# A change to a kernel

A Trainium2 kernel in raw Bass. Each change is traced through the code before it is run; then its result is given, and at the end why.

## The inputs

From the reference program:

~~~python
D_MODEL = 1024
BATCH = 1
SEQ = 256
DEPTH = 4
GRID_W = 64
CTX_LEN = 256
N_MIXERS = 3
N_A = (DEPTH + 2) // 3
N_B = (DEPTH + 1) // 3
N_C = DEPTH // 3
DA_HEADS = 8
DA_HEAD_DIM = D_MODEL // (2 * DA_HEADS)
Q_BLOCK = 128
RET_HEADS = 4
RET_QK_DIM = D_MODEL // RET_HEADS
RET_V_DIM = 2 * RET_QK_DIM
RET_CHUNK = 128
NA_HEADS = 16
NA_HEAD_DIM = D_MODEL // NA_HEADS
NA_KH = 8
NA_KW = 16
FFN_HIDDEN = -(-8 * D_MODEL // (3 * 256)) * 256
ROPE_BASE = 10000.0
EPS = 1e-6
F32 = jnp.float32
kernel_name = 'hybrid_diffattn_retention_natten_prefix_trunk'
_drawn_inputs = setup_inputs
def setup_inputs(seed: int = 0) -> dict:
    key = jax.random.key(seed)
    ks = jax.random.split(key, 24)
    D = D_MODEL
    def nrm(k, shape, s):
        return jax.random.normal(k, shape, F32) * s
    gamma0 = 1.0 - 2.0 ** (-5.0 - jnp.arange(RET_HEADS, dtype=F32))
    decay_base = jnp.log(gamma0) - jnp.log1p(-gamma0)
    ret_in_w = 2 * RET_HEADS * RET_QK_DIM + 2 * RET_HEADS * RET_V_DIM
    return {
        'x': nrm(ks[0], (BATCH, SEQ, D), 1.0),
        'c': nrm(ks[1], (BATCH, D), 1.0),
        'ctx': nrm(ks[2], (BATCH, CTX_LEN, D), 1.0),
        'c_ctx': nrm(ks[3], (D,), 1.0),
        'w_ada': nrm(ks[4], (DEPTH, D, 6 * D), 0.5 * D ** -0.5),
        'b_ada': nrm(ks[5], (DEPTH, 6 * D), 0.02),
        'norm_g': 1.0 + nrm(ks[6], (DEPTH, 2, D), 0.02),
        'ffn_in': nrm(ks[7], (DEPTH, D, 2 * FFN_HIDDEN), D ** -0.5),
        'ffn_out': nrm(ks[8], (DEPTH, FFN_HIDDEN, D), FFN_HIDDEN ** -0.5),
        'final_g': 1.0 + nrm(ks[9], (D,), 0.02),
        'da_w_qkv': nrm(ks[10], (N_A, D, 3 * D), D ** -0.5),
        'da_w_o': nrm(ks[11], (N_A, D, D), D ** -0.5),
        'da_lambda': nrm(ks[12], (N_A, 4, DA_HEAD_DIM), 0.1),
        'da_subln': 1.0 + nrm(ks[13], (N_A, 2 * DA_HEAD_DIM), 0.02),
        'ret_w_in': nrm(ks[14], (N_B, D, ret_in_w), D ** -0.5),
        'ret_w_o': nrm(ks[15], (N_B, RET_HEADS * RET_V_DIM, D), (RET_HEADS * RET_V_DIM) ** -0.5),
        'ret_decay': decay_base[None, None, :] + nrm(ks[16], (N_B, 2, RET_HEADS), 0.1),
        'na_w_qkv': nrm(ks[17], (N_C, D, 3 * D), D ** -0.5),
        'na_w_o': nrm(ks[18], (N_C, D, D), D ** -0.5),
        'na_rpb': nrm(ks[19], (N_C, NA_HEADS, 2 * NA_KH - 1, 2 * NA_KW - 1), 0.02),
    }
def setup_inputs(seed=0):
    import zlib
    import numpy as np
    out = dict(_drawn_inputs(seed))
    spreads = {}
    factors = {'norm_g': 3.697, 'final_g': 7.923, 'da_lambda': 4.369, 'da_subln': 7.722, 'na_rpb': 64.0}
    for name, (base, spread) in spreads.items():
        noise = np.random.default_rng([zlib.crc32(name.encode()), seed]).standard_normal(out[name].shape)
        drawn = base * np.exp(spread * noise) if base else spread * noise
        out[name] = __import__('jax').numpy.asarray(drawn.astype(out[name].dtype))
    for name, factor in factors.items():
        out[name] = (out[name] * factor).astype(out[name].dtype)
    return out
~~~

## The kernel

This version passes the check below. Parts that the changes do not touch are left out, as marked.

~~~python
import math
from contextlib import ExitStack
import numpy as np
import concourse.bass as bass
from concourse import mybir
F32 = mybir.dt.float32
F32R = mybir.dt.float32r
F16 = mybir.dt.float16
ALU = mybir.AluOpType
ACT = mybir.ActivationFunctionType
AX = mybir.AxisListType
P = 128
D = 1024
KT = D // P
SEQ = 256
# ... lines 16 to 18 left out
GRID_W = 64
ROWS = SEQ // GRID_W
HIDDEN = -(-8 * D // (3 * 256)) * 256
JT = HIDDEN // P
DA_HEADS = 8
DA_DIM = D // (2 * DA_HEADS)
# ... lines 25 to 32 left out
RPB_PAD = 2 * GRID_W - 1
MOD = 6 * KT
# ... lines 35 to 46 left out
ADA_TAIL = (1, 9)
ADA_PROJECT = (1, 1, 1, 1, 0, 0)
LOOPED = 4
ADA_TRIPS = ((10, 4), (1, 0))
# ... lines 51 to 56 stand in the diff
V_BANKS = ((0, 1, 2, 3), (6, 7, 4, 5))
LAST_O, LAST_MS = 4, 5
Q_AHEAD = 3
Q_BETWEEN = 2
COLS = (slice(0, SEQ), slice(SEQ, TOK))
MS_BANKS = ((3, 4), (7, 6))
KINDS = [li % 3 for li in range(DEPTH)]
MIXER_UNITS = {0: 4 * KT, 1: RET_HEADS * 12 + 2 * KT, 2: 4 * KT}
FFN_UNITS = 3 * JT
UNITS = sum(MIXER_UNITS[k] + FFN_UNITS for k in KINDS)
def shape_tables():
    t = np.arange(SEQ)
    rows, cols = (t // GRID_W).astype(np.float32), (t % GRID_W).astype(np.float32)
# ... lines 70 to 73 left out
    half = DA_DIM // 2
# ... lines 75 to 91 left out
class Links:
    def __init__(self, eng, sem):
        self.eng, self.sem, self.base, self.n = eng, sem, 0, 0
# ... lines 95 to 98 left out
    def loop(self, trips, per):
        return _LinkedLoop(self, trips, per)
class _LinkedLoop:
# ... lines 102 to 104 left out
        self.loop = links.eng.Fori(0, trips)
# ... lines 106 to 109 left out
    def __exit__(self, *error):
# ... lines 111 to 113 left out
        return self.loop.__exit__(*error)
class Layer:
    def __init__(self, sem, li, first_unit):
        self.li, self.kind, self.par = li, KINDS[li], li % 2
        self.n, self.nf = first_unit, first_unit + MIXER_UNITS[self.kind]
        self.zq = li < DEPTH - 1
        self.W = TOK if self.zq else SEQ
        self.na = self.kind == 2
        self.da = sum(k == 0 for k in KINDS[:li])
# ... lines 123 to 134 stand in the diff
        if self.kind == 1:
            self.darg_ready = sem(f"darg_ready_{li}")
            self.dexp_ready = sem(f"dexp_ready_{li}")
            self.rot_ready = sem(f"rot_ready_{li}")
# ... lines 139 to 144 left out
        else:
# ... lines 146 to 149 left out
            self.negmax = sem(f"negmax_{li}")
            self.e_ready = sem(f"e_ready_{li}")
            self.a_ready = sem(f"a_ready_{li}")
            self.t_done = sem(f"t_done_{li}")
# ... lines 154 to 159 stand in the diff
        self.u_lo_ready = sem(f"u_lo_ready_{li}")
        self.out_done = sem(f"out_done_{li}")
def ada_start(li):
    return ADA_MIXER if li == 0 else MOD * (li + 1)
# ... lines 164 to 167 left out
def out_bank(L, m):
    return ((7, 6) if L.zq else (6, 7))[m] if m < 2 else OUT_REST[m - 2]
# ... lines 170 to 175 left out
def trunk(nc, xT_in, cond_in, weights, ada_w, ada_b, gains, final_g, lam_in, subln_in, decay_in,
          rpb_in, da_rope_in, ret_rope_in, ret_exp_in, na_mask_in, ident_in, out, layers=DEPTH):
    with ExitStack() as ctx:
        def sb(name, shape, dt=F32, at=ctx):
            return at.enter_context(nc.sbuf_tensor(name, shape, dt))
        def sem(name):
            return ctx.enter_context(nc.semaphore(name))
        mod = sb("mod", [P, 2, MOD, 2])
        amp = sb("amp", [P, 2, 2, KT, 2])
# ... lines 185 to 200 left out
        w_hi = sb("w_hi", [P, RING, D], F32R)
        w_lo = sb("w_lo", [P, RING, D], F32R)
        xT = sb("xT", [P, KT, TOK])
        h_hi = sb("h_hi", [P, KT, TOK], F32R)
# ... lines 205 to 210 stand in the diff
        with ExitStack() as s:
            u_hi = sb("u_hi", [P, JT, TOK], F32R, s)
            u_lo = sb("u_lo", [P, JT, TOK], F32R, s)
            ada_raw = sb("ada_raw", [P, ADA_RING, D], F32, s)
        with ExitStack() as s:
            sb("before_cond", [P, 2 * JT - 4, TOK], F32, s)
# ... lines 217 to 223 left out
        with ExitStack() as s:
# ... lines 225 to 246 left out
            with ExitStack() as s2:
                sb("before_mask", [P, RPB_PAD], F32, s2)
                na_mask = sb("na_mask", [P, GRID_W], F32, s2)
                bias = sb("bias", [P, 2, 2, 2, SEQ], F32, s2)
# ... lines 251 to 274 left out
            decay = sb("decay", [P, 2, 2, SEQ], F32, s)
            darg = sb("darg", [P, 2, SEQ], F32, s)
        rpb_skew = nc.dram_tensor("rpb_skew", (NA_HEADS * 7, GRID_W, RPB_PAD), F32, kind="Internal").ap()
# ... lines 278 to 283 stand in the diff
        raw_loaded = [sem(f"raw_loaded{r}") for r in range(RING)]
        small_in, table_in = sem("small_in"), sem("table_in")
        x_loaded = [sem(f"x_loaded{i}") for i in range(2)]
        hi_ready, lo_ready, unit_used = sem("hi_ready"), sem("lo_ready"), sem("unit_used")
# ... lines 288 to 295 left out
        x_new, sq_ready = (sem("x_new"), sem("z_new")), (sem("x_sq_ready"), sem("z_sq_ready"))
        ssum_step = (sem("x_ssum_step"), sem("z_ssum_step"))
        ms_done, rstd_ready = (sem("x_ms_done"), sem("z_ms_done")), (sem("x_rstd_ready"), sem("z_rstd_ready"))
        norm_t, h_hi_ready = (sem("x_norm_t"), sem("z_norm_t")), (sem("x_h_hi_ready"), sem("z_h_hi_ready"))
        h_ready = (sem("x_h_ready"), sem("z_h_ready"))
# ... lines 301 to 306 left out
        for li in range(layers):
# ... lines 308 to 313 left out
        for L in plan:
            apart += [KT - L.first, 4 if L.zq else 0]
        def z_tiles(q):
            return sum(apart[:q])
# ... lines 318 to 332 left out
        def _(sp):
# ... lines 334 to 418 left out
            def bias_load(L, t, slot, reused):
                row = GRID_W * RPB_PAD
# ... lines 421 to 474 left out
        def _(pool):
# ... lines 476 to 479 left out
            with pool.Fori(0, (UN - KT) // RING) as i:
                for r in range(RING):
                    for j, part in enumerate(HALVES):
                        pool.wait_ge(hi_ready, i * (2 * RING) + (2 * KT + 2 * r + j + 1))
                        nc.gpsimd.tensor_tensor(out=w_lo[:, r, part], in0=w_raw[:, r, part], in1=w_hi[:, r, part],
                                                op=ALU.subtract).then_inc(lo_ready, 1)
        @block.tensor
        def _(pe):
            def mm(dst, lhsT, rhs, start, stop, **kw):
                return nc.tensor.matmul(dst, lhsT, rhs, start=start, stop=stop, **kw)
            def three(dst, stat, mov, start, stop, **kw):
                mm(dst, stat[0], mov[0], start, False, **kw)
                mm(dst, stat[0], mov[1], False, False, **kw)
                return mm(dst, stat[1], mov[0], False, stop, **kw)
            def weight(slot, a, b):
                r = slot % RING
                return w_hi[:, r, a:b], w_lo[:, r, a:b]
            def first(n):
                pe.wait_ge(lo_ready, n * 2 + 1)
            def take(n):
                pe.wait_ge(lo_ready, n * 2 + 2)
            def unit(n, slot, dst, src, W, k0=0, start=True, stop=True, tiles=range(KT), at=0):
                if tiles[0] < KT // 2:
                    first(n)
                for k in tiles:
                    if k == max(KT // 2, tiles[0]):
                        take(n)
                    last = three(dst[:, at:W], weight(slot, k * P, k * P + P),
                                 (src[0][:, k0 + k, at:W], src[1][:, k0 + k, at:W]),
                                 start and k == 0, stop and k == KT - 1)
                return last
            H = (h_hi, h_lo)
            def last_square_sum(q):
                pe.wait_ge(ssum_step[0], KT * (q + 1) - 1)
                b = bank[MS_BANKS[q % 2][0]][:, COLS[0]]
                mm(b, ones[:, :], ssum[:, COLS[0]], True, False)
                pe.wait_ge(sq_ready[0], KT * (q + 1))
                mm(b, ones[:, :], tmp[:, 1, COLS[0]], False, True).then_inc(ms_done[0], 1)
                pe.sem_inc(ssum_step[0], 1)
            def rows(slot, banks, c, tiles, q=None):
                for k in tiles:
                    if q is not None:
                        pe.wait_ge(h_ready[c], q * KT + k + 1)
                    for g, b in enumerate(banks):
# ... lines 524 to 543 stand in the diff
                rows(n, bank[0:2], 1, range(KT), q).then_inc(unit_used, 2)
                rows(n + 2, bank[2:4], 1, range(KT)).then_inc(unit_used, 2)
            def square_sum(q, c):
                pe.wait_ge(ssum_step[0], KT * (q + 1))
                if c and z_tiles(q + 1):
                    pe.wait_ge(ssum_step[1], z_tiles(q + 1))
                mm(bank[MS_BANKS[q % 2][c]][:, COLS[c]], ones[:, :], ssum[:, COLS[c]], True, True).then_inc(ms_done[c], 1)
            def value_blocks(L, slot, blocks, k, half=0):
# ... lines 552 to 557 left out
            def first_values(L):
# ... lines 559 to 576 left out
                for c in range(2):
                    pe.wait_ge(h_ready[c], KT)
# ... lines 579 to 597 left out
            def values(L, q):
                for s in range(4):
                    for k in (2 * s, 2 * s + 1):
# ... lines 601 to 604 left out
                        pe.wait_ge(h_ready[0], q * KT + k + 1)
# ... lines 606 to 622 left out
            def attention(L):
# ... lines 624 to 644 left out
                def weighted(t, dst):
                    pe.wait_ge(L.vst_ready, t + 1)
                    copies = 0
                    for j, kb in enumerate((2, 3, 0, 1)):
# ... lines 649 to 656 left out
                        for sub in range(subs):
                            lo, hi = (64 * sub, 64 * sub + 64) if L.na else (0, P)
# ... lines 659 to 664 left out
                def score(j):
                    lo, hi = 64 * (j % 2), 64 * (j % 2) + 64
# ... lines 667 to 674 left out
                def score_pairs():
                    for j in (0, 2, 4):
                        for qb in ((j // 2,) if j < 4 else (2, 3)):
                            for part, (q, k) in enumerate(((nq_hi, nk_hi), (nq_hi, nk_lo), (nq_lo, nk_hi))):
                                for sub in range(2):
                                    rows = slice(64 * sub, 64 * sub + 64)
# ... lines 681 to 701 left out
                def tile_da(t, slot, place):
# ... lines 703 to 728 left out
                    pe.wait_ge(L.qk_act, (t + 1) * (1 + L.zq))
# ... lines 730 to 753 left out
            def project(L, q, last_turn, last_weighted, last_mean_square):
                e0 = KT * q
                if L.kind != 1:
# ... lines 757 to 760 left out
                    if not L.na:
                        pe.wait_ge(L.ors_ready, KT - 1)
# ... lines 763 to 779 left out
                    for s in range(4, L.first):
                        part(s, range(KT)).then_inc(unit_used, 1)
                    for s in range(L.first, KT):
                        unit(n + s, n + s, bank[out_bank(L, s)], (y_hi, y_lo), SEQ).then_inc(L.half_done, 1)
                    for s in range(L.first, KT):
                        pe.wait_ge(x_new[0], e0 + s + 1)
                        if s == L.first:
                            unit(n + s, n + s, bank[out_bank(L, s)], (y_hi, y_lo), TOK, at=SEQ, tiles=range(KT // 2))
                            square_sum(q, 0)
# ... lines 789 to 796 stand in the diff
                    R = (ry_hi, ry_lo)
                    with pe.Fori(0, 3) as i:
                        for s in range(2):
                            pe.wait_ge(x_new[0], i * 2 + (e0 + s - 1))
                            u = 2 * s
                            pe.wait_ge(L.y_lo_ready, KT)
                            unit(i * 4 + (n + u), n + u, bank[s], R, L.W, stop=False).then_inc(unit_used, 1)
# ... lines 804 to 808 left out
                    for s in range(2):
                        unit(n + 2 * s, n + 2 * s, bank[4 + s], R, SEQ, stop=False)
                        unit(n + 2 * s + 1, n + 2 * s + 1, bank[4 + s], R, SEQ, KT, start=False).then_inc(L.half_done, 1)
                    for s in range(2):
                        pe.wait_ge(x_new[0], e0 + 7 + s)
                        if s == 0:
                            unit(n, n, bank[4], R, TOK, stop=False, at=SEQ, tiles=range(KT // 2))
                            square_sum(q, 0)
                        unit(n + 2 * s, n + 2 * s, bank[4 + s], R, TOK, stop=False, at=SEQ,
                             tiles=range(0 if s else KT // 2, KT)).then_inc(unit_used, 1)
                        unit(n + 2 * s + 1, n + 2 * s + 1, bank[4 + s], R, TOK, KT, start=False, at=SEQ)                            .then_inc(unit_used, 1)
            def retention(L, q):
                def head(h, opens):
                    def head_unit(u, b, **kw):
                        unit(h * 12 + (L.n + u), L.n + u, bank[b], H, TOK, **kw).then_inc(unit_used, 1)
# ... lines 824 to 830 stand in the diff
                        for u in range(2, 4):
                            pe.wait_ge(L.y_ready, h * ET + (u + 1))
                            head_unit(u, u)
                    for s in range(4):
                        for kk in range(2):
                            if kk == 0:
                                first(h * 12 + (L.n + 4 + s))
                            else:
                                take(h * 12 + (L.n + 4 + s))
# ... lines 840 to 866 left out
                    mm(bank[1][:, :], ones[:, :], ssum[:, :], True, True).then_inc(L.oms_done, 1)
                    unit(h * 12 + (L.n + 10), L.n + 10, bank[2], H, TOK, tiles=range(3, KT)).then_inc(unit_used, 1)
# ... lines 869 to 871 left out
                with pe.Fori(0, RET_HEADS - 1) as i:
                    head(i + 1, False)
            def ffn(L, q):
                n, li = L.nf, L.li
# ... lines 876 to 884 stand in the diff
                        pair(i * 4 + (n + 4 + 2 * s), n + 2 * s, bank[2 * s:2 * s + 2])
                n += 2 * JT
                lead = (JT // 2) % 4
                body = JT // 2 - lead
                def moving(t, k, a, b):
                    return t[:, bass.ds(k, 1), a:b].rearrange("p a n -> p (a n)")
                for half in range(2):
                    banks = bank[4 * half:4 * half + 4]
                    if half and ada:
                        pe.wait_ge(ada_done, MOD * (li + 2))
                    def step(n_at, slot, k_at, begin, signal):
# ... lines 896 to 901 left out
                        for j, (kk, m) in enumerate(pairs):
                            if kk and not any(kk for kk, _ in pairs[:j]):
                                take(n_at)
                            if begin and half == 0 and kk == 0 and m in (0, 2):
                                pe.wait_ge(L.u_free, JT + 1 + m // 2)
                            if m == 0:
                                pe.wait_ge(L.u_lo_ready, JT if half else k_at + (kk + 1))
# ... lines 909 to 914 left out
                    if half:
# ... lines 916 to 931 left out
                        for s in range(body, body + lead):
                            for m in range(4):
                                if s == body:
                                    pe.wait_ge(x_new[0], KT * (q + 1) + 5 + m)
# ... lines 936 to 965 left out
        def _(act):
# ... lines 967 to 969 left out
            def conv(c, i=0, stride=0):
# ... lines 971 to 976 left out
                for part in HALVES:
                    nc.scalar.activation(w_hi[:, r, part], w_raw[:, r, part], ACT.Copy).then_inc(hi_ready, 1)
# ... lines 979 to 987 left out
            def square(e, m, W, slot):
                act.wait_ge(x_new[0], e)
                src = xT[:, m, 0:W] if isinstance(m, int) else xT[:, bass.ds(m, 1), 0:W].rearrange("p a n -> p (a n)")
                nc.scalar.activation(tmp[:, slot, 0:W], src, ACT.Square).then_inc(sq_ready[0], 1)
            def stream_square(q, m, c):
                act.wait_ge(x_new[c], z_tiles(q + 1) - (KT - 1 - m) if c else KT * q + m + 1)
                nc.scalar.activation(tmp[:, m % 2, COLS[c]], xT[:, m, COLS[c]], ACT.Square).then_inc(sq_ready[c], 1)
            def rsqrt(W, src, count, ready, at=0):
                own(nc.scalar.activation(lnm[:, at:W], src, ACT.Ln, bias=eps_c[:, 0:1], scale=1.0 / count))
                nc.scalar.activation(rstd[:, at:W], lnm[:, at:W], ACT.Exp, scale=-0.5).then_inc(ready, 1)
# ... lines 998 to 1003 stand in the diff
                nc.scalar.activation(h_hi[:, m, COLS[c]], tmp[:, m % 2, COLS[c]], ACT.Identity,
                                     bias=mod[:, L.par, at, c:c + 1]).then_inc(h_hi_ready[c], 1)
            def context(q, L):
                root(q, 1)
                for m in range(KT):
                    high(q, L, m, 1)
# ... lines 1010 to 1067 left out
            def first_values(L):
                for m in range(KT):
# ... lines 1070 to 1074 left out
                    for c in range(2):
                        act.wait_ge(norm_t[c], m + 1)
                        nc.scalar.activation(h_full[:, m % 2, COLS[c]], tmp[:, m % 2, COLS[c]], ACT.Identity,
                                             bias=mod[:, 0, m, c:c + 1]).then_inc(h_full_ready[c], 1)
# ... lines 1079 to 1101 left out
            def attention(L):
                n = L.n + KT
                def exps(t, places):
                    for p in places:
# ... lines 1106 to 1114 left out
                        else:
                            for qb in range(2):
                                dst = (n_z if L.na else e_z)[:, sub, qb, :]
                                col = 4 * sub + 2 + qb
                                last = nc.scalar.activation(dst, bank[j][:, qb * CTX:qb * CTX + CTX], ACT.Exp,
                                                            bias=st[:, 0, col:col + 1],
# ... lines 1121 to 1143 left out
                def high(t, o_bank, ms_bank, between=None):
                    act.wait_ge(L.pv_done, t + 1)
                    o = bank[o_bank][:, 0:L.W]
                    y = y_hi[:, bass.ds(t, 1), 0:L.W].rearrange("p a n -> p (a n)")
                    if L.na:
                        nc.scalar.activation(y, o, ACT.Copy).then_inc(L.y_hi_ready, 1)
                    else:
                        nc.scalar.activation(tmp[:, 1, 0:L.W], o, ACT.Square).then_inc(L.osq_ready, 1)
                        act.wait_ge(L.oms_done, t + 1)
                        rsqrt(L.W, bank[ms_bank][:, 0:L.W], 2 * DA_DIM, L.ors_ready)
                        if between is not None:
                            between()
                        act.wait_ge(L.y_ready, t + 1)
                        nc.scalar.activation(y, tmp[:, 0, 0:L.W], ACT.Copy).then_inc(L.y_hi_ready, 1)
                def tile_na(t, c, i, place):
# ... lines 1159 to 1165 left out
                    nc.scalar.activation(nk_hi[:, :], bank[7][:, :], ACT.Copy).then_inc(L.qk_act, 1)
# ... lines 1167 to 1172 left out
                def tile_da(t, c, i, place):
# ... lines 1174 to 1183 left out
                    nc.scalar.activation(kT[:, SEQ:TOK], bank[7][:, SEQ:TOK], ACT.Copy).then_inc(L.qk_act, 1)
# ... lines 1185 to 1213 left out
                exps(KT - 1, range(1, L.banks))
                value_rows(KT - 1)
                turned(KT - 1)
                high(KT - 1, LAST_O, LAST_MS)
            def project(L, q):
                if L.kind != 1:
                    n = L.n + 3 * KT
# ... lines 1221 to 1231 stand in the diff
                            conv(n + AHEAD + m + lead)
                else:
                    n = L.n + 12 * RET_HEADS
                    with act.Fori(0, 3) as i:
# ... lines 1236 to 1239 left out
            def retention(L):
                def head(h, last):
# ... lines 1242 to 1247 left out
                    nc.scalar.activation(lnm[:, :].rearrange("p (a n) -> p a n", a=2), ret_exp[:, 3, :, :], ACT.Exp,
                                         scale=lg_cur[:, 1:2]).then_inc(L.dexp_ready, 1)
# ... lines 1250 to 1265 left out
                    for tb in range(4):
# ... lines 1267 to 1270 left out
                        nc.scalar.activation(rv_hi[:, tb, :], bank[4 + tb][:, :], ACT.Copy).then_inc(L.high_ready, 1)
                    hconv(7, 8)
                    for g in range(3):
                        act.wait_ge(L.sT_ready, h * 3 + (g + 1))
                        nc.scalar.activation(sT_hi[:, g, :], sT[:, g, :], ACT.Copy).then_inc(L.high_ready, 1)
                    def kept(k):
                        nc.scalar.activation(ry_hi[:, k, :], ry[:, k, :], ACT.Copy).then_inc(L.y_hi_ready, 1)
# ... lines 1278 to 1282 left out
                    for e in range(ET):
# ... lines 1284 to 1286 left out
                        nc.scalar.activation(tmp[:, e % 2, :], bank[4 + e][:, :], ACT.Square).then_inc(L.osq_ready, 1)
                    act.wait_ge(L.oms_done, h + 1)
                    rsqrt(TOK, bank[1][:, :], RET_V, L.ors_ready)
                    def gate(e):
                        if e == 0:
                            act.wait_ge(L.ors_ready, h + 2)
# ... lines 1293 to 1295 left out
                        nc.scalar.activation(gate_buf(e), bank[(3, 0, 2, 3)[e]][:, :], ACT.Silu).then_inc(L.silu_g, 1)
                    def high(e):
                        act.wait_ge(L.y_ready, h * ET + (ET + e + 1))
                        nc.scalar.activation(ry_hi[:, h * ET + e, :], tmp[:, e % 2, :], ACT.Copy).then_inc(L.y_hi_ready, 1)
# ... lines 1300 to 1320 left out
                with own.loop(RET_HEADS - 1, 1) as h:
                    head(h, False)
                head(RET_HEADS - 1, True)
            def ffn(L, e0):
                n, li = L.nf, L.li
                ada = li + 1 < layers
                if ada:
                    act.wait_ge(cond_loaded, 16 * (li + 2))
# ... lines 1329 to 1337 stand in the diff
                                             tmp[:, s, 0:L.W], ACT.Copy).then_inc(L.u_hi_ready, 1)
                        conv(n + AHEAD + 2 * s + 1, i, 4)
                n += 2 * JT
                log_exp_tables()
                convs(n + AHEAD, JT // 2)
                for m in range(4):
                    square(e0 + m + 1, m, L.W, m % 2)
                convs(n + JT // 2 + AHEAD, JT // 2 - 3)
# ... lines 1346 to 1362 left out
            act.sem_inc(hi_ready, 2 * KT)
# ... lines 1364 to 1366 left out
            for L in plan:
# ... lines 1368 to 1376 left out
                elif L.kind == 1:
# ... lines 1378 to 1380 left out
                    values(L)
                    attention(L)
                q = 2 * L.li + 1
# ... lines 1384 to 1391 stand in the diff
                    after_attention(q, L, L.nf)
                ffn(L, KT * (q + 1))
            root(NORMS, 0)
        @block.vector
        def _(dve):
            own = Links(dve, dve_own)
            V = nc.vector
            def row(t, m, W):
                return t[:, m, 0:W] if isinstance(m, int) else t[:, bass.ds(m, 1), 0:W].rearrange("p a n -> p (a n)")
# ... lines 1401 to 1459 left out
            def rest_products(count):
                for p in range(turn[0], turn[0] + count):
# ... lines 1462 to 1467 left out
                    row = (a - a0) % LOOPED
# ... lines 1469 to 1493 left out
            def residual(L, which, src, m, W):
                for c in range(W // SEQ):
                    last = stream_residual(L, which, src, m, c)
                last.then_inc(x_new[0], 1)
# ... lines 1498 to 1501 left out
            def add_square(e, slot, W, first=False):
                dve.wait_ge(sq_ready[0], e)
                if not first:
                    dve.wait_ge(ssum_step[0], e - 1)
                V.tensor_tensor(out=ssum[:, 0:W], in0=ssum[:, 0:W], in1=tmp[:, slot, 0:W], op=ALU.add)\
                    .then_inc(ssum_step[0], 1)
            def add_stream_square(q, m, c):
# ... lines 1509 to 1512 left out
                V.tensor_tensor(out=ssum[:, COLS[c]], in0=ssum[:, COLS[c]], in1=tmp[:, m % 2, COLS[c]], op=ALU.add)\
                    .then_inc(ssum_step[c], 1)
            def rooted(q, c):
                dve.wait_ge(rstd_ready[c], q + 1)
                own(V.memset(ssum[:, COLS[c]], 0.0))
            def scaled(q, L, m, c):
                if m >= 2:
                    dve.wait_ge(h_ready[c], q * KT + m - 1)
# ... lines 1521 to 1526 stand in the diff
                V.scalar_tensor_tensor(out=h_lo[:, m, COLS[c]], in0=tmp[:, m % 2, COLS[c]],
                                       scalar=mod[:, L.par, at, c:c + 1], in1=h_hi[:, m, COLS[c]].bitcast(F32),
                                       op0=ALU.add, op1=ALU.subtract).then_inc(h_ready[c], 1)
            def stream_norm(q, L, c):
                rooted(q, c)
                scaled(q, L, 0, c)
                for m in range(1, KT):
                    scaled(q, L, m, c)
                    low_part(q, L, m - 1, c)
                low_part(q, L, KT - 1, c)
            def after_feed_forward(q, P_, L, n):
                def x_residual(m):
                    dve.wait_ge(P_.out_done, 6 + m - 3)
                    stream_residual(P_, 5, bank[m], m, 0).then_inc(x_new[0], 1)
                def z_residual(m):
# ... lines 1542 to 1545 left out
                    stream_residual(P_, 5, bank[m], m, 1).then_inc(x_new[1], 1)
# ... lines 1547 to 1565 left out
            def after_attention(q, L):
                n = L.n + 3 * KT
                def x_residual(m):
                    dve.wait_ge(L.half_done, m - 4)
                    stream_residual(L, 2, bank[out_bank(L, m)], m, 0).then_inc(x_new[0], 1)
                def z_residual(m):
                    dve.wait_ge(unit_used, n + m + 1)
                    stream_residual(L, 2, bank[out_bank(L, m)], m, 1).then_inc(x_new[1], 1)
# ... lines 1574 to 1683 left out
            def attention(L, e0):
# ... lines 1685 to 1753 left out
                def tile_da(t, place, extra=(0, 0, 0)):
# ... lines 1755 to 1762 left out
                    dve.wait_ge(L.qk_act, t * (1 + L.zq) + (1 + L.zq))
# ... lines 1764 to 1797 left out
                low(KT - 1, LAST_O)
            def project(L, q):
                e0 = KT * q
                if L.kind != 1:
# ... lines 1802 to 1807 stand in the diff
                        if L.li == 0:
                            if m:
                                add_square(e0 + m, (m - 1) % 2, L.W)
                            rest_products(ADA_PROJECT[m + 1])
                        elif m < KT - 1:
                            add_square(e0 + m + 1, m % 2, L.W)
                    if L.li == 0:
                        add_square(e0 + L.first, (L.first - 1) % 2, L.W)
# ... lines 1816 to 1823 left out
            def retention(L):
                def head(h, last):
                    own(V.tensor_copy(lg_cur[:, :].unsqueeze(2), log_g[:, :, bass.ds(h, 1)]))
                    own(V.tensor_scalar(darg[:, :, :], ret_exp[:, 1, :, :], lg_cur[:, 1:2], None, ALU.mult))
                    V.scalar_tensor_tensor(out=darg[:, :, :], in0=ret_exp[:, 0, :, :], scalar=lg_cur[:, 0:1],
                                           in1=darg[:, :, :], op0=ALU.mult, op1=ALU.add).then_inc(L.darg_ready, 1)
# ... lines 1830 to 1832 left out
                    half = [tmp[:, j // 2, SEQ * (j % 2):SEQ * (j % 2) + SEQ] for j in range(4)]
                    def highs(count):
                        dve.wait_ge(L.high_ready, h * RET_HIGHS + count)
                    for x in range(2):
# ... lines 1837 to 1847 left out
                        V.tensor_tensor(out=rq_lo[:, pair, SEQ:TOK], in0=low_banks[:, pair, SEQ:TOK],
                                        in1=rq_hi[:, pair, SEQ:TOK].bitcast(F32), op=ALU.subtract).then_inc(L.low_ready, 1)
                    for x in range(2):
                        highs((4, 6)[x])
                        pair = slice(2 * x, 2 * x + 2)
                        V.tensor_tensor(out=rq_lo[:, pair, 0:SEQ], in0=rq[:, pair, 0:SEQ],
                                        in1=rq_hi[:, pair, 0:SEQ].bitcast(F32), op=ALU.subtract).then_inc(L.low_ready, 1)
                    for tb in range(4):
                        highs(7 + tb)
                        V.tensor_tensor(out=rv_lo[:, tb, :], in0=bank[4 + tb][:, :], in1=rv_hi[:, tb, :].bitcast(F32),
                                        op=ALU.subtract).then_inc(L.low_ready, 1)
# ... lines 1859 to 1865 left out
                    for g in range(3):
                        highs(11 + g)
                        V.tensor_tensor(out=sT_lo[:, g, :], in0=sT[:, g, :], in1=sT_hi[:, g, :].bitcast(F32),
                                        op=ALU.subtract).then_inc(L.low_ready, 1)
                    def kept(k):
                        dve.wait_ge(L.y_hi_ready, (k if k < KT else KT + RET_SPLIT.index(k)) + 1)
                        V.tensor_tensor(out=ry_lo[:, k, :], in0=ry[:, k, :], in1=ry_hi[:, k, :].bitcast(F32),
                                        op=ALU.subtract).then_inc(L.y_lo_ready, 1)
# ... lines 1874 to 1884 left out
                    def gated(e):
# ... lines 1886 to 1890 left out
                        V.tensor_tensor(out=tmp[:, e % 2, :] if last else row(ry, h * ET + e, TOK), in0=ssum[:, :],
                                        in1=gate_buf(e), op=ALU.mult).then_inc(L.y_ready, 1)
                    def low(e):
                        dve.wait_ge(L.y_hi_ready, KT + RET_SPLIT.index(h * ET + e) + 1)
                        V.tensor_tensor(out=ry_lo[:, h * ET + e, :], in0=tmp[:, e % 2, :],
                                        in1=ry_hi[:, h * ET + e, :].bitcast(F32), op=ALU.subtract).then_inc(L.y_lo_ready, 1)
# ... lines 1897 to 1918 left out
            def ffn(L, e0):
# ... lines 1920 to 1932 left out
                def hidden(i, j0, r0, per):
                    for s in range(2):
                        j = i * 2 + (j0 + s)
                        dve.wait_ge(L.silu_ready, j + 1)
                        V.tensor_tensor(out=tmp[:, s, 0:L.W], in0=bank[2 * s + 1][:, 0:L.W], in1=lnm[:, 0:L.W],
                                        op=ALU.mult).then_inc(L.u_free, 1)
                        if per and s == 0:
                            ada_units(i, r0, per, 0, per // 2)
                        dve.wait_ge(L.u_hi_ready, j + 1)
                        V.tensor_tensor(out=row(u_lo, j, L.W), in0=tmp[:, s, 0:L.W],
                                        in1=row(u_hi, j, L.W), op=ALU.subtract).then_inc(L.u_lo_ready, 1)
                        if per and s == 0:
                            ada_units(i, r0, per, per // 2, per // 2)
                if ada:
                    j0, r0 = 0, 0
                    for trips, per in ADA_TRIPS:
                        with own.loop(trips, per + 2 if per else 0) as i:
                            hidden(i, j0, r0, per)
                        j0 += 2 * trips
                        r0 += trips * per
                    for k in range(0, ada_last(li), LOOPED):
                        ada_units(0, r0, 0, k, LOOPED)
# ... lines 1955 to 1962 stand in the diff
                    for m in range(4):
                        if half:
                            dve.wait_ge(L.out_done, 6 + m + 1)
# ... lines 1966 to 1969 left out
                        residual(L, 5, bank[4 * half + m], 4 * half + m, L.W)
# ... lines 1971 to 1974 left out
            dve.sem_inc(x_new[0], KT)
            for L in plan:
                if L.kind == 1:
                    dve.sem_inc(L.y_ready, ET)
                    dve.sem_inc(L.ors_ready, 1)
            def constant_parts():
# ... lines 1981 to 1983 left out
                V.tensor_reduce(out=lam_sum[:, :, :], in_=lam_pr[:, :, :, :], axis=AX.X, op=ALU.add).then_inc(small_parts, 1)
# ... lines 1985 to 2001 left out
            for L in plan:
# ... lines 2003 to 2008 left out
                if L.kind == 1:
# ... lines 2010 to 2012 left out
                        values(L)
                    attention(L, 0)
                q = 2 * L.li + 1
# ... lines 2016 to 2022 stand in the diff
                    after_attention(q, L)
                ffn(L, KT * (q + 1))
            dve.wait_ge(rstd_ready[0], NORMS + 1)
            for m, count in OUT_PARTS:
                if layers == DEPTH:
                    V.tensor_tensor(out=xT[:, m:m + count, 0:SEQ], in0=xT[:, m:m + count, SEQ:TOK],
                                    in1=rstd[:, 0:SEQ].unsqueeze(1).to_broadcast([P, count, SEQ]), op=ALU.mult)\
# ... lines 2030 to 2039 left out
def _stream(inputs, layers):
    units = []
    seen = {0: 0, 1: 0, 2: 0}
    for li in range(layers):
        kind = KINDS[li]
        at = seen[kind]
# ... lines 2046 to 2088 left out
    W = SEQ if layers == DEPTH else TOK
# ... lines 2090 to 2094 left out
~~~

## The check

Each version is built for the chip and then run in the instruction-level simulator with its race detector on. The run must end, and the outputs must be finite and agree with the reference within bounds. A version can fail by a data race, a semaphore race, a deadlock, NaN or inf, wrong values, a read of memory that it has not written, or a refusal by the build. The simulator fills memory that was never written with NaN and refuses most reads of bytes that still belong to an earlier tile.

## Change 1, to the kernel above

~~~diff
--- before.py
+++ after.py
@@ -51,6 +51,7 @@
 RET_HIGHS, RET_LOWS = 13, 11
 RET_SPLIT = (8, 9, 12, 10, 11, 13, 14, 15)
 OUT_REST = (3, 0, 1, 2, 4, 5)
+WIDE = SEQ + 2
 OUT_AHEAD = 4
 OUT_PARTS = ((0, 4), (4, 2), (6, 2))
 HALVES = (slice(0, D // 2), slice(D // 2, D))
@@ -123,12 +124,14 @@
         self.banks = 6 if self.zq else 4
         self.groups = (3 if self.zq else 2) * (2 if self.na else 1)
         self.first = (5 if self.kind != 1 else 6) if self.zq else KT
-        self.half_done = sem(f"half_done_{li}")
+        if self.zq:
+            self.half_done = sem(f"half_done_{li}")
         self.v_done = sem(f"v_done_{li}")
         self.s_done = sem(f"s_done_{li}")
-        self.osq_ready = sem(f"osq_ready_{li}")
-        self.oms_done = sem(f"oms_done_{li}")
-        self.ors_ready = sem(f"ors_ready_{li}")
+        if self.kind != 2:
+            self.osq_ready = sem(f"osq_ready_{li}")
+            self.oms_done = sem(f"oms_done_{li}")
+            self.ors_ready = sem(f"ors_ready_{li}")
         self.y_ready = sem(f"y_ready_{li}")
         self.y_hi_ready = sem(f"y_hi_ready_{li}")
         self.y_lo_ready = sem(f"y_lo_ready_{li}")
@@ -154,6 +157,9 @@
             self.aT_ready = sem(f"aT_ready_{li}")
             self.vst_ready = sem(f"vst_ready_{li}")
             self.pv_done = sem(f"pv_done_{li}")
+        if not self.zq:
+            self.shift_high = sem(f"shift_high_{li}")
+            self.scaled_ready = sem(f"scaled_ready_{li}")
         self.silu_ready = sem(f"silu_ready_{li}")
         self.u_free = sem(f"u_free_{li}")
         self.u_hi_ready = sem(f"u_hi_ready_{li}")
@@ -205,6 +211,7 @@
         h_lo = sb("h_lo", [P, KT, TOK], F32R)
         lnm = sb("lnm", [P, TOK])
         ssum_rstd = sb("ssum_rstd", [P, 2, TOK])
+        open_shift = sb("open_shift", [P, 4])
         ssum, rstd = ssum_rstd[:, 0, :], ssum_rstd[:, 1, :]
         tmp = sb("tmp", [P, 2, TOK])
         lg_t = ssum[:, 0:8 * RET_HEADS].rearrange("p (k a) -> p k a", k=4)
@@ -278,6 +285,8 @@
         low_banks = ctx.enter_context(nc.psum_tensor("low_banks", [P, 4, TOK], F32))
         high_banks = ctx.enter_context(nc.psum_tensor("high_banks", [P, 4, TOK], F32))
         bank = [low_banks[:, b, :] for b in range(4)] + [high_banks[:, b, :] for b in range(4)]
+        def raw_part(L, m):
+            return bank[out_bank(L, m)][:, 0:SEQ]
         cond_p = high_banks[:, :, :].rearrange("p (c a) n -> p c (a n)", c=2)
         cond_row = ada_rest[0:1, 4:6, :]
         cond_wide = [low_banks[:, 0:2, :], high_banks[:, 1:3, :]]
@@ -524,20 +533,45 @@
                         last = three(b[:, COLS[c]], weight(slot + g, k * P, k * P + P),
                                      (h_hi[:, k, COLS[c]], h_lo[:, k, COLS[c]]), k == 0, k == KT - 1)
                 return last
-            def opening(n, q, context):
+            def opening_unscaled(n, q):
+                front, rear = range(KT // 2), range(KT // 2, KT)
+                def by_high(slot, banks):
+                    for k in front:
+                        pe.wait_ge(h_ready[0], q * KT + k + 1)
+                        for g, b in enumerate(banks):
+                            hi = weight(slot + g, k * P, k * P + P)[0]
+                            mm(b[:, 0:WIDE], hi, h_hi[:, k, 0:WIDE], k == 0, False)
+                            mm(b[:, 0:WIDE], hi, h_lo[:, k, 0:WIDE], False, False)
+                def by_low(slot, banks):
+                    for k in front:
+                        for g, b in enumerate(banks):
+                            mm(b[:, 0:WIDE], weight(slot + g, k * P, k * P + P)[1], h_hi[:, k, 0:WIDE], False, False)
+                def whole(slot, banks):
+                    for k in rear:
+                        pe.wait_ge(h_ready[0], q * KT + k + 1)
+                        for g, b in enumerate(banks):
+                            last = three(b[:, 0:WIDE], weight(slot + g, k * P, k * P + P),
+                                         (h_hi[:, k, 0:WIDE], h_lo[:, k, 0:WIDE]), False, k == KT - 1)
+                    last.then_inc(unit_used, 2)
+                for u in (0, 2):
+                    banks = bank[u:u + 2]
+                    pe.wait_ge(hi_ready, (n + u + 1) * 2 + 2)
+                    by_high(n + u, banks)
+                    if u == 0:
+                        last_square_sum(q)
+                    first(n + u + 1)
+                    by_low(n + u, banks)
+                    take(n + u + 1)
+                    whole(n + u, banks)
+            def opening(n, q):
                 front, rear = range(KT // 2), range(KT // 2, KT)
                 first(n + 1)
                 rows(n, bank[0:2], 0, front, q)
                 first(n + 3)
-                if context and q % 2 and z_tiles(q + 1) > z_tiles(q) + 2:
+                if q % 2 and z_tiles(q + 1) > z_tiles(q) + 2:
                     pe.wait_ge(x_new[1], z_tiles(q + 1) - 2)
                 rows(n + 2, bank[2:4], 0, front)
-                last = rows(n, bank[0:2], 0, rear, q)
-                if not context:
-                    last.then_inc(unit_used, 2)
-                    take(n + 3)
-                    rows(n + 2, bank[2:4], 0, rear).then_inc(unit_used, 2)
-                    return
+                rows(n, bank[0:2], 0, rear, q)
                 square_sum(q, 1)
                 take(n + 3)
                 rows(n + 2, bank[2:4], 0, rear)
@@ -789,8 +823,6 @@
                         tiles = range(KT // 2 if s == L.first else 0, KT)
                         unit(n + s, n + s, bank[out_bank(L, s)], (y_hi, y_lo), TOK, at=SEQ, tiles=tiles)\
                             .then_inc(unit_used, 1)
-                    if not L.zq:
-                        last_square_sum(q)
                 else:
                     pe.wait_ge(L.y_ready, RET_HEADS * ET + 2)
                     n = L.n + 12 * RET_HEADS
@@ -824,7 +856,7 @@
                     pe.wait_ge(L.ors_ready, h + 1)
                     pe.wait_ge(L.y_ready, h * ET + 2)
                     if opens:
-                        opening(L.n, q, True)
+                        opening(L.n, q)
                     else:
                         head_unit(0, 0)
                         head_unit(1, 1)
@@ -876,9 +908,13 @@
                 ada = li + 1 < layers
                 def pair(at, slot, banks):
                     for g in range(2):
-                        unit(at + g, slot + g, banks[g], H, L.W).then_inc(unit_used, 1)
-                pe.wait_ge(L.u_free, 2)
-                opening(n, q, L.zq)
+                        unit(at + g, slot + g, banks[g], H, L.W if L.zq else WIDE).then_inc(unit_used, 1)
+                if L.zq:
+                    pe.wait_ge(L.u_free, 2)
+                    opening(n, q)
+                else:
+                    pe.wait_ge(h_ready[0], KT * q + 6)
+                    opening_unscaled(n, q)
                 with pe.Fori(0, JT // 2 - 1) as i:
                     for s in range(2):
                         pe.wait_ge(L.u_free, i * 2 + (s + 3))
@@ -998,6 +1034,9 @@
             def root(q, c):
                 act.wait_ge(ms_done[c], q + 1)
                 rsqrt(TOK if c else SEQ, bank[MS_BANKS[q % 2][c]][:, COLS[c]], D, rstd_ready[c], SEQ * c)
+            def gained(q, L, m):
+                nc.scalar.activation(raw_part(L, m), xT[:, m, 0:SEQ], ACT.Copy, scale=amp[:, L.par, q % 2, m, 0:1])\
+                    .then_inc(norm_t[0], 1)
             def high(q, L, m, c):
                 act.wait_ge(norm_t[c], q * KT + m + 1)
                 at = 3 * KT * (q % 2) + m
@@ -1221,11 +1260,16 @@
                     lead = 0 if L.li else 3
                     for m in range(lead):
                         conv(n + AHEAD + m)
+                    if not L.zq:
+                        nc.scalar.activation(h_hi[:, :, SEQ:WIDE], mod[:, L.par, 3 * KT:4 * KT, 0:1].to_broadcast([P, KT, 2]),
+                                             ACT.Copy).then_inc(L.shift_high, 1)
                     for m in range(L.first):
                         late = not L.zq and m >= 5
                         if not lead and not late:
                             conv(n + AHEAD + m)
                         square(KT * q + m + 1, m, L.W, m % 2)
+                        if not L.zq:
+                            gained(q, L, m)
                         if late:
                             conv(n + AHEAD + m)
                         elif lead and m + lead < L.first:
@@ -1329,9 +1373,13 @@
                     nc.scalar.activation(cond_p, cond_l[:, :, :], ACT.Silu).then_inc(cond_ready, 1)
                 with act.Fori(0, JT // 2) as i:
                     for s in range(2):
-                        act.wait_ge(unit_used, i * 4 + (n + 2 * s + 2))
-                        nc.scalar.activation(lnm[:, 0:L.W], bank[2 * s][:, 0:L.W], ACT.Silu)\
-                            .then_inc(L.silu_ready, 1)
+                        if L.zq:
+                            act.wait_ge(unit_used, i * 4 + (n + 2 * s + 2))
+                            nc.scalar.activation(lnm[:, 0:L.W], bank[2 * s][:, 0:L.W], ACT.Silu).then_inc(L.silu_ready, 1)
+                        else:
+                            act.wait_ge(L.scaled_ready, i * 2 + (s + 1))
+                            nc.scalar.activation(lnm[:, 0:SEQ], bank[2 * s][:, 0:SEQ], ACT.Silu,
+                                                 bias=open_shift[:, 2 * s:2 * s + 1]).then_inc(L.silu_ready, 1)
                         conv(n + AHEAD + 2 * s, i, 4)
                         act.wait_ge(L.u_free, i * 2 + (s + 3))
                         nc.scalar.activation(u_hi[:, bass.ds(i * 2 + s, 1), 0:L.W].rearrange("p a n -> p (a n)"),
@@ -1384,8 +1432,7 @@
                 project(L, q)
                 if not L.zq:
                     root(q, 0)
-                    for m in range(KT):
-                        high(q, L, m, 0)
+                    nc.scalar.preload_act_table_set("silu_and_others")
                 elif L.kind == 1:
                     after_retention(q, L, L.nf)
                 else:
@@ -1521,6 +1568,13 @@
                 V.scalar_tensor_tensor(out=tmp[:, m % 2, COLS[c]], in0=xT[:, m, COLS[c]],
                                        scalar=amp[:, L.par, q % 2, m, c:c + 1], in1=rstd[:, COLS[c]], op0=ALU.mult,
                                        op1=ALU.mult).then_inc(norm_t[c], 1)
+            def raw_high(q, L, m):
+                dve.wait_ge(norm_t[0], q * KT + m + 1)
+                V.tensor_copy(h_hi[:, m, 0:SEQ], raw_part(L, m)).then_inc(h_hi_ready[0], 1)
+            def raw_low(q, L, m):
+                dve.wait_ge(h_hi_ready[0], q * KT + m + 1)
+                V.tensor_tensor(out=h_lo[:, m, 0:SEQ], in0=raw_part(L, m), in1=h_hi[:, m, 0:SEQ].bitcast(F32), op=ALU.subtract)\
+                    .then_inc(h_ready[0], 1)
             def low_part(q, L, m, c):
                 dve.wait_ge(h_hi_ready[c], q * KT + m + 1)
                 at = 3 * KT * (q % 2) + m
@@ -1802,6 +1856,20 @@
                     n = L.n + 3 * KT
                     if L.li == 0:
                         rest_products(ADA_PROJECT[0])
+                    if not L.zq:
+                        dve.wait_ge(L.shift_high, 1)
+                        V.tensor_tensor(out=h_lo[:, :, SEQ:WIDE], in0=mod[:, L.par, 3 * KT:4 * KT, 0:1].to_broadcast([P, KT, 2]),
+                                        in1=h_hi[:, :, SEQ:WIDE].bitcast(F32), op=ALU.subtract)
+                        for m in range(KT):
+                            dve.wait_ge(unit_used, n + m + 1)
+                            residual(L, 2, bank[out_bank(L, m)], m, L.W)
+                            if m:
+                                raw_high(q, L, m - 1)
+                                add_square(e0 + m, (m - 1) % 2, L.W)
+                                raw_low(q, L, m - 1)
+                        raw_high(q, L, KT - 1)
+                        raw_low(q, L, KT - 1)
+                        return
                     for m in range(L.first):
                         dve.wait_ge(unit_used, n + m + 1)
                         residual(L, 2, bank[out_bank(L, m)], m, L.W)
@@ -1955,8 +2023,21 @@
                     own(V.memset(ssum[:, :], 0.0))
                     modulation(li + 1)
                 else:
-                    with dve.Fori(0, JT // 2) as i:
-                        hidden(i, 0, 0, 0)
+                    with own.loop(JT // 2, 2) as i:
+                        for s in range(2):
+                            dve.wait_ge(unit_used, i * 4 + (n + 2 * s + 2))
+                            V.tensor_copy(open_shift[:, 2 * s:2 * s + 2].unsqueeze(2), low_banks[:, 2 * s:2 * s + 2, SEQ:SEQ + 1])
+                            V.tensor_tensor(out=bank[2 * s][:, 0:SEQ], in0=bank[2 * s][:, 0:SEQ], in1=rstd[:, 0:SEQ], op=ALU.mult)\
+                                .then_inc(L.scaled_ready, 1)
+                            own(V.tensor_tensor(out=bank[2 * s + 1][:, 0:SEQ], in0=bank[2 * s + 1][:, 0:SEQ], in1=rstd[:, 0:SEQ],
+                                                op=ALU.mult))
+                            dve.wait_ge(L.silu_ready, i * 2 + (s + 1))
+                            V.scalar_tensor_tensor(out=tmp[:, s, 0:SEQ], in0=bank[2 * s + 1][:, 0:SEQ],
+                                                   scalar=open_shift[:, 2 * s + 1:2 * s + 2], in1=lnm[:, 0:SEQ], op0=ALU.add,
+                                                   op1=ALU.mult).then_inc(L.u_free, 1)
+                            dve.wait_ge(L.u_hi_ready, i * 2 + (s + 1))
+                            V.tensor_tensor(out=row(u_lo, i * 2 + s, SEQ), in0=tmp[:, s, 0:SEQ], in1=row(u_hi, i * 2 + s, SEQ),
+                                            op=ALU.subtract).then_inc(L.u_lo_ready, 1)
                 n += 2 * JT
                 for half in range(1 if L.zq else 2):
                     n += JT // 2
@@ -2016,7 +2097,7 @@
                 project(L, q)
                 dve.sem_inc(L.u_free, 2)
                 if not L.zq:
-                    stream_norm(q, L, 0)
+                    rooted(q, 0)
                 elif L.kind == 1:
                     after_retention(q, L)
                 else:
~~~

### Trace

1. Hunks in order.
 - `WIDE = 258`.
 - `half_done` exists only for `zq`; `osq/oms/ors_ready` only for kind != 2; new `shift_high`, `scaled_ready` for the last layer.
 - New SBUF tile `open_shift` [P,4].
 - `raw_part`: columns 0:256 of `out_bank`.
 - PE: `opening_unscaled` (banks 0-3, bank 7, `hi_ready`, `lo_ready`, `unit_used`); `opening` loses its non-context path; `last_square_sum` leaves `project`; the retention call changes; in the last layer `ffn` pairs use 258 columns and PE waits on `h_ready` before `opening_unscaled`.
 - ACT: `gained` writes PSUM and `norm_t[0]`; a shift column goes into `h_hi`; Silu takes a bias and `scaled_ready`; `high` is replaced by a table preload.
 - DVE: `raw_high`, `raw_low`, a new project loop, a new ffn loop with `own.loop(11, 2)`, and `rooted` in place of `stream_norm`.

2. Numbers for the changed layer: li=3, kind 0, `zq` false, W=256, `first`=8, par=1, q=7, e0=56. HIDDEN=2816, so JT=22 and JT//2=11. `out_bank` for m=0..7 is 6,7,3,0,1,2,4,5. `MS_BANKS[1][0]` is 7.

3. Algebra. The old h was amp·x·rstd + shift. The new one sends amp·x through the matmul, with shift in columns 256 and 257. DVE multiplies columns 0:256 by rstd, then adds the shift product: ACT as a bias for the gate, `op0=ALU.add` for the value. `mod[:, par, 24:32, 0:1]` equals the old index `3*KT*(q%2)+m`, c=0. rstd varies with token only, so it commutes with the product over features. The result is equal.

4. Do the shift columns overwrite context data still being read? ACT reaches `project` after `high(KT-1,...)`, which waits `L.pv_done` at 8. PE matmuls complete in program order, as the Trainium skill's TensorE page states, so the qkv units have finished reading. DVE writes `h_lo` columns after `wait_ge(L.shift_high, 1)`. PE sees both through `h_ready`, incremented later on DVE.

5. ACT/DVE handshake, first trip. DVE `residual(0)` brings `x_new[0]` to 57; ACT squares m=0, then `gained` writes bank 6 and brings `norm_t[0]` to 57. That write follows the residual's read of bank 6. DVE m=1: residual (58), `raw_high(0)` waits 57, `add_square(57, slot 0)`, `raw_low(0)`. Middle m=4: bank 1, `norm_t` 61, while `raw_high(3)`/`raw_low` read their own bank 0. Last: `raw_high(7)` waits 64, which `gained(7)` supplies. Adds are e0+1..e0+7, so `ssum_step` is 63, exactly what `last_square_sum` expects (`KT*(q+1)-1`). The eighth square sits in slot 1, which it reads.

6. Could a square overwrite an unadded one? Square m=2 (slot 0) waits `x_new` 59, from residual 2, issued after the add of square 0. VectorE is strict FIFO, so when residual 2 brings `x_new` to 59 that add has finished. Closed.

7. Semaphores changing hands: `norm_t[0]` moves from DVE to ACT. ACT had waited for 56 in `high` at q=6, so earlier increments are ordered. `h_hi_ready[0]` moves from ACT to DVE, and DVE had waited for 56 in `low_part`. No wait can be met by a foreign increment.

8. Removed waits. PE drops `u_free >= 2` and has `h_ready[0] >= 62`, meaning m=0..5 are fully split; those occupy banks 6,7,3,0,1,2. The opening writes 0-3 and the sum writes 7. Remaining m=6,7 are in banks 4,5, untouched until the output halves. So no PSUM collision with DVE's `raw_low` or ACT's `gained`.

9. Deadlock by the moved square sum? `root(7,0)` on ACT needs `ms_done`; PE first needs `hi_ready` for nf+1. `lead = 0 if L.li else 3` gives 0, so ACT emits eight convs, n+AHEAD..n+AHEAD+7 = nf+AHEAD-1, all before `root`. AHEAD's line is left out; it needs to be at least 2. u=2 needs nf+3; even a conv inside ffn follows only the first Silu, which depends on units nf, nf+1. `h_ready` 62 needs residual 6 and gained 5; PE's project has no `x_new` wait since `range(8, 8)` is empty. `shift_high` comes before any conv, so DVE's first wait is harmless. No cycle.

10. Count for `hi_ready`: Pool waits 2*KT+2r+j+1 for the unit after the preincrement, so unit n is high at 2n+2. PE waits `(n+u+1)*2+2`, covering both units. `by_low` uses front tiles after `first(n+u+1)`, the rest after `take`. `start` is true only on the first k=0 matmul per bank; banks 0, 1 and 7 hold one group each, so zero regions do not cross. 258 fp32 columns fit a 2 KiB bank. `unit_used` grows by 2 twice, as before.

11. FFN loop. i=0,s=0: DVE waits `unit_used` n+2, copies column 256 of banks 0,1, scales bank 0 (`scaled_ready` 1), scales bank 1 under `own`. ACT Silu reads bank 0 while DVE touches bank 1. DVE waits `silu_ready` 1, writes tmp[0], `u_free` 3. ACT waits `i*2+s+3`=3, writes `u_hi`; DVE waits `u_hi_ready` 1. PE refills banks 0,1 at `u_free` 3. i=5,s=1: scaled 12, u_free 14. Last i=10,s=1: scaled 22, u_free 24, matching `JT+1+m//2` at most 24. Two `own` calls per trip match `loop(11, 2)`.

12. Same-engine read of `open_shift` as scalar: the copy precedes two operations and the `own` wait, so the stale-scalar hazard described for VectorE is covered. ACT reads its column after `scaled_ready`, incremented behind the copy. Reuse next trip follows `silu_ready`. `lnm` is rewritten by ACT only after the `u_free` wait. tmp[1] is overwritten after `rooted` waits `rstd_ready` 8, after the sum matmul.

13. Operands. `raw_low` has one PSUM input; `scalar_tensor_tensor` has one PSUM tensor; PSUM writes are fp32. ACT Copy with a [P,1] scale is within what ACTIVATE takes. `tensor_copy` into F32R casts on DVE, as h_lo's writes do. `preload_act_table_set("silu_and_others")` is not shown elsewhere; the Trainium skill does not list that set, a residual risk.

14. Gated semaphores: printed uses of `half_done` in attention layers sit under `range(L.first, KT)` or `after_attention`; the rms ones under `not L.na` or else branches. Left-out lines may hold others. `open_shift` adds 16 bytes per partition; the total cannot be formed.

15. Weighing. No printed line yields a fault. The riskiest access is PE overwriting banks 0-3 and 7 that held raw parts, closed by `pe.wait_ge(h_ready[0], KT * q + 6)`. The forecast is a pass, with doubt on hidden lines and the preload name.

Verdict before the run: it passes the check (chance of passing: 80 in 100).

### Result

The version passed the check. It also gave the right result on a Trainium2 chip.

## Why change 1 passed

A near version failed with a data race:

~~~text
PsumBankConflict: PSUM bank conflict (core 0): DVE READ(high_banks) and the earlier Activation WRITE(high_banks) both use PSUM bank 6, partitions 0-31, and nothing orders them: the earlier instruction is Activation instruction #1640 and engine DVE is only synchronized with Activation instructions through #1636.
Prior Instruction I-12076 : ACT Activation out=[dt.float32@high_banks_set+1280:[[2048, 128], [1, 256]]] in=[dt.float32@xT_set+512:[[4096, 128], [1, 256]], 0, dt.float32@amp_set+50:[[64, 128], [1, 1]], 0] func=ActivationFunctionType.Copy  update:S[x_norm_t]++1
[cut]
~~~

From that version to this one (the hunks that bear on the fault; one other is left out):

~~~diff
--- before.py
+++ after.py
@@ -52,5 +52,4 @@
 RET_SPLIT = (8, 9, 12, 10, 11, 13, 14, 15)
 OUT_REST = (3, 0, 1, 2, 4, 5)
-RAW_AT = ((6, 0), (6, 1), (7, 1))
 WIDE = SEQ + 2
 OUT_AHEAD = 4
@@ -287,7 +286,6 @@
         high_banks = ctx.enter_context(nc.psum_tensor("high_banks", [P, 4, TOK], F32))
         bank = [low_banks[:, b, :] for b in range(4)] + [high_banks[:, b, :] for b in range(4)]
-        def raw_part(m):
-            b, half = RAW_AT[m % len(RAW_AT)]
-            return bank[b][:, half * SEQ:half * SEQ + SEQ]
+        def raw_part(L, m):
+            return bank[out_bank(L, m)][:, 0:SEQ]
         cond_p = high_banks[:, :, :].rearrange("p (c a) n -> p c (a n)", c=2)
         cond_row = ada_rest[0:1, 4:6, :]
@@ -916,5 +914,5 @@
                     opening(n, q)
                 else:
-                    pe.wait_ge(x_new[0], KT * q + 6)
+                    pe.wait_ge(h_ready[0], KT * q + 6)
                     opening_unscaled(n, q)
                 with pe.Fori(0, JT // 2 - 1) as i:
@@ -1038,7 +1036,5 @@
                 rsqrt(TOK if c else SEQ, bank[MS_BANKS[q % 2][c]][:, COLS[c]], D, rstd_ready[c], SEQ * c)
             def gained(q, L, m):
-                if m >= len(RAW_AT):
-                    act.wait_ge(h_ready[0], q * KT + m + 1 - len(RAW_AT))
-                nc.scalar.activation(raw_part(m), xT[:, m, 0:SEQ], ACT.Copy, scale=amp[:, L.par, q % 2, m, 0:1])\
+                nc.scalar.activation(raw_part(L, m), xT[:, m, 0:SEQ], ACT.Copy, scale=amp[:, L.par, q % 2, m, 0:1])\
                     .then_inc(norm_t[0], 1)
             def high(q, L, m, c):
@@ -1573,10 +1569,10 @@
                                        scalar=amp[:, L.par, q % 2, m, c:c + 1], in1=rstd[:, COLS[c]], op0=ALU.mult,
                                        op1=ALU.mult).then_inc(norm_t[c], 1)
-            def raw_high(q, m):
+            def raw_high(q, L, m):
                 dve.wait_ge(norm_t[0], q * KT + m + 1)
-                V.tensor_copy(h_hi[:, m, 0:SEQ], raw_part(m)).then_inc(h_hi_ready[0], 1)
-            def raw_low(q, m):
+                V.tensor_copy(h_hi[:, m, 0:SEQ], raw_part(L, m)).then_inc(h_hi_ready[0], 1)
+            def raw_low(q, L, m):
                 dve.wait_ge(h_hi_ready[0], q * KT + m + 1)
-                V.tensor_tensor(out=h_lo[:, m, 0:SEQ], in0=raw_part(m), in1=h_hi[:, m, 0:SEQ].bitcast(F32), op=ALU.subtract)\
+                V.tensor_tensor(out=h_lo[:, m, 0:SEQ], in0=raw_part(L, m), in1=h_hi[:, m, 0:SEQ].bitcast(F32), op=ALU.subtract)\
                     .then_inc(h_ready[0], 1)
             def low_part(q, L, m, c):
~~~

The place most likely to break is ACT's `gained` writing PSUM while DVE still reads the previous tile's raw part. ACT's only printed gate on DVE there is `act.wait_ge(x_new[0], e)` in `square`. For m=1 that is 58, met by residual 1, and DVE issues `raw_high` and `raw_low` of tile 0 after that residual. The two engines therefore overlap by design.

The line that keeps this legal is `return bank[out_bank(L, m)][:, 0:SEQ]`. Tiles 0..7 get banks 6,7,3,0,1,2,4,5, all different. Residual m has read its bank before `gained` m writes it, and DVE reads it back only after `norm_t[0]` reaches 56+m+1.

The near version used `RAW_AT = ((6, 0), (6, 1), (7, 1))`. Its message names a Copy from `xT_set+512` with scale `amp_set+50` into `high_banks_set+1280`: `gained` of tile 1, bank 6, second half. The DVE read is likely `raw_high` or `raw_low` of tile 0, in the first half. The wait in the near `gained` began at m=3 and guarded only reuse of the same half.

The rule is from the PSUM page and the message: order two engines by bank and quadrant; disjoint columns do not help.

The spread over banks 0-3 needs `pe.wait_ge(h_ready[0], KT * q + 6)`: 62 covers tiles 0..5, hence banks 0-3 and 7.

The trace in hindsight. Step 5 decided it: it placed the residual's read of bank 6 before `gained` 0, and had `raw_high(3)` read bank 0 while `gained` 4 used bank 1. Step 2 gave the eight distinct banks, though the trace never said outright that `gained` m+1 runs unordered beside DVE's reads of tile m. Step 8 closed the PE side; 62 recounts as 7*8+6.

Steps 9 and 14 rested on left-out lines (the value of AHEAD, other uses of the gated semaphores, the space total). The result settles those, and step 13's doubt over `preload_act_table_set("silu_and_others")`: it builds, and the version ran correctly on a chip.

To carry over. When intermediate tiles are staged in PSUM between ScalarE and VectorE, list the bank of each tile and check that the writer of tile m+1 never shares a bank and quadrant with an unordered read of tile m, even in disjoint columns. When the staging moves to other banks, check that the next matmul's wait covers the last reader of each.
